# A change to a kernel

A Trainium2 kernel in Tile for eight cores. Each change is traced through the code before it is run; then its result is given, and at the end why.

## The inputs

From the reference program:

~~~python
D_MODEL = 1024
BATCH = 1
SEQ = 512
DEPTH = 2
N_META = 16
N_MIXERS = 2
EXPAND = 2
D_INNER = EXPAND * D_MODEL
RMS_EPS = 1e-6
N_RWKV_LAYERS = (DEPTH + 1) // 2
N_MLA_LAYERS = DEPTH // 2
RWKV_HEAD = 64
RWKV_HEADS = D_INNER // RWKV_HEAD
DECAY_LORA = 64
AAA_LORA = 64
RWKV_WIDTHS = (D_INNER, D_INNER, D_INNER, D_INNER, DECAY_LORA, AAA_LORA)
N_LERP = len(RWKV_WIDTHS)
RWKV_IN = sum(RWKV_WIDTHS)
GN_EPS = 64e-5
MLA_HEADS = 16
QK_NOPE = 128
QK_ROPE = 64
V_HEAD = 128
Q_LORA = 512
KV_LORA = 256
MLA_IN = Q_LORA + KV_LORA + QK_ROPE + D_INNER
ROPE_THETA = 10000.0
Q_BLOCK = 128
kernel_name = "hybrid_rwkv7_mla_meta_sandwich"
_drawn_inputs = setup_float32
def setup_float32(seed: int = 0) -> dict:
    key = jax.random.key(0)
    ks = jax.random.split(key, 24)
    f32 = jnp.float32
    nrm = lambda k, shape, s: jax.random.normal(k, shape, f32) * s
    NR, NM = N_RWKV_LAYERS, N_MLA_LAYERS
    return {
        "x": nrm(ks[0], (BATCH, SEQ, D_MODEL), 1.0),
        "meta_tokens": nrm(ks[1], (N_META, D_MODEL), 1.0),
        "norm_pre": 1.0 + nrm(ks[2], (DEPTH, D_MODEL), 0.02),
        "norm_post": 1.0 + nrm(ks[3], (DEPTH, D_MODEL), 0.02),
        "rwkv_mu": jax.random.uniform(ks[4], (NR, N_LERP, D_MODEL), f32),
        "rwkv_w_in": nrm(ks[5], (NR, D_MODEL, RWKV_IN), D_MODEL ** -0.5),
        "rwkv_w0": -2.0 + nrm(ks[6], (NR, D_INNER), 0.5),
        "rwkv_w2": nrm(ks[7], (NR, DECAY_LORA, D_INNER), 0.5 * DECAY_LORA ** -0.5),
        "rwkv_a0": nrm(ks[8], (NR, D_INNER), 0.1),
        "rwkv_a2": nrm(ks[9], (NR, AAA_LORA, D_INNER), 0.5 * AAA_LORA ** -0.5),
        "rwkv_k_k": 0.85 + nrm(ks[10], (NR, D_INNER), 0.05),
        "rwkv_k_a": 1.0 + nrm(ks[11], (NR, D_INNER), 0.05),
        "rwkv_r_k": nrm(ks[12], (NR, D_INNER), 0.1),
        "rwkv_ln_w": 1.0 + nrm(ks[13], (NR, D_INNER), 0.02),
        "rwkv_ln_b": nrm(ks[14], (NR, D_INNER), 0.02),
        "rwkv_w_out": nrm(ks[15], (NR, D_INNER, D_MODEL), D_INNER ** -0.5),
        "mla_w_in": nrm(ks[16], (NM, D_MODEL, MLA_IN), D_MODEL ** -0.5),
        "mla_q_norm": 1.0 + nrm(ks[17], (NM, Q_LORA), 0.02),
        "mla_w_q_up": nrm(ks[18], (NM, Q_LORA, MLA_HEADS * (QK_NOPE + QK_ROPE)), Q_LORA ** -0.5),
        "mla_kv_norm": 1.0 + nrm(ks[19], (NM, KV_LORA), 0.02),
        "mla_w_kv_up": nrm(ks[20], (NM, KV_LORA, MLA_HEADS * (QK_NOPE + V_HEAD)), KV_LORA ** -0.5),
        "mla_w_out": nrm(ks[21], (NM, D_INNER, D_MODEL), D_INNER ** -0.5),
    }
def setup_float32(seed=0):
    import zlib
    import numpy as np
    out = dict(_drawn_inputs(seed))
    spreads = {}
    factors = {'rwkv_k_k': 3.247,
     'rwkv_ln_w': 2.969,
     'mla_q_norm': 5.321,
     'mla_kv_norm': 3.479,
     'rwkv_ln_b': 3.634}
    for name, (base, spread) in spreads.items():
        noise = np.random.default_rng([zlib.crc32(name.encode()), seed]).standard_normal(out[name].shape)
        drawn = base * np.exp(spread * noise) if base else spread * noise
        out[name] = __import__('jax').numpy.asarray(drawn.astype(out[name].dtype))
    for name, factor in factors.items():
        out[name] = (out[name] * factor).astype(out[name].dtype)
    return out
def setup_inputs():
    return {k: jnp.asarray(v).astype(jnp.bfloat16) for k, v in setup_float32(0).items()}
~~~

## The kernel

This version passes the check below. Parts that the changes do not touch are left out, as marked.

~~~python
import math
import numpy as np
import ml_dtypes
import concourse.bass as bass
import concourse.tile as tile
from concourse import mybir
F = mybir.dt.float32
B = mybir.dt.bfloat16
U16 = mybir.dt.uint16
A = mybir.AluOpType
# ... lines 11 to 17 stand in the diff
        "rwkv_w0": (None, S8),
        "rwkv_w2": (None, None, S8),
        "rwkv_a0": (None, S8),
        "rwkv_a2": (None, None, S8),
        "rwkv_k_k": (None, S8),
        "rwkv_k_a": (None, S8),
        "rwkv_r_k": (None, S8),
        "rwkv_ln_w": (None, S8),
# ... lines 26 to 29 left out
def _consts():
    cols = {}
    parts = []
    off = 0
    def add(name, a):
        nonlocal off
        cols[name] = (off, a.shape[1])
# ... lines 37 to 53 left out
    add("cen", np.eye(128) - bd / 64.0)
    add("i64", np.eye(128)[:, :64] + np.eye(128)[:, 64:])
    ncol1 = off
    add("cmask", np.where(i[:, None] >= i[None, :], 0.0, -1e30))
    half = 32
    inv = np.exp(-math.log(10000.0) * np.arange(half, dtype=np.float32) / half)
    pos = np.arange(16, 528, dtype=np.float32)
    ang = pos[None, :] * inv[:, None]
# ... lines 62 to 74 stand in the diff
    cols, ncol1, big, pk = _consts()
    cdram = nc.inline_tensor(big, name="kconst")
    pkdram = nc.inline_tensor(pk, name="kropek")
    pid = nc.partition_id()
    from contextlib import ExitStack
    es = ExitStack()
    cp = es.enter_context(tc.sbuf_pool(name="cp", bufs=1))
    NC_ = big.shape[1]
    cst = cp.tile([128, NC_], B, name="cst")
    def C(name, lo=0, hi=None):
        o, w = cols[name]
        return cst[:, o + lo:o + (w if hi is None else hi)]
# ... lines 87 to 106 stand in the diff
    SY.dma_start(out=wl[:], in_=win[:, :, 8192:8320])
    wa2 = pp_.tile([128, 2, 256], B, name="wa2")
# ... lines 109 to 125 stand in the diff
    V.memset(epsc[:], 1e-6)
    dummy = cp.tile([128, 1], F, name="dummy")
    krz = cp.tile([128, 2, 528], B, name="krz")
    mwin = ins["mla_w_in"][0].rearrange("(k p) n -> p k n", p=128)
    wqu = ins["mla_w_q_up"][0].rearrange("(k p) (h c) -> p k h c", p=128, h=2)
    wq = cp.tile([128, 4, 2, 128], B, name="wq")
    wqr = cp.tile([128, 4, 2, 64], B, name="wqr")
    wqs = cp.tile([128, 4, 2, 64], B, name="wqs")
    for h in range(2):
        SY.dma_start(out=wq[:, :, h, :], in_=wqu[:, :, h, 0:128])
        SY.dma_start(out=wqr[:, :, h, :], in_=wqu[:, :, h, 128:192])
    wkv = cp.tile([128, 2, 2, 256], B, name="wkv")
    SY.dma_start(out=wkv[:], in_=ins["mla_w_kv_up"][0].rearrange("(k p) (h c) -> p k h c", p=128, h=2))
    pc = cp.tile([128, 116], F, name="pc")
    yt = cp.tile([128, 8, 2, 66], B, name="yt")
    with ExitStack() as p1:
        sp = p1.enter_context(tc.sbuf_pool(name="sp", bufs=1))
        ps = p1.enter_context(tc.psum_pool(name="ps", bufs=1))
        def pt(tag, bufs, shape=(128, 512), dt=F):
            return ps.tile(list(shape), dt, tag=tag, bufs=bufs, name=tag)
        pp = pt("pj", 2, (128, 128), B)
        PE.transpose(pp[:, 0:128], prow[:], ident)
        V.tensor_copy(out=pc[:, 14:78], in_=pp[:, 0:64])
        def late_params():
            pp = pt("pj", 2, (128, 128), B)
            PE.transpose(pp[:, 0:128], prob[:], ident)
            V.tensor_copy(out=pc[:, 0:14], in_=pp[:, 0:14])
            V.tensor_copy(out=pc[:, 78:84], in_=pp[:, 16:22])
            V.tensor_scalar(out=pc[:, 100:116], in0=pp[:, 22:38], scalar1=0.5, scalar2=None, op0=A.mult)
            V.tensor_scalar(out=pc[:, 84:88], in0=pc[:, 0:4], scalar1=0.5, scalar2=None, op0=A.mult)
            V.tensor_scalar(out=pc[:, 88:90], in0=pc[:, 6:8], scalar1=0.5, scalar2=None, op0=A.mult)
            V.tensor_scalar(out=pc[:, 90:92], in0=pc[:, 6:8], scalar1=-0.5, scalar2=1.0, op0=A.mult, op1=A.add)
            for m in range(2):
                V.tensor_scalar(out=rkb[:, m, :], in0=C("bd"), scalar1=pc[:, 8 + m:9 + m], scalar2=None, op0=A.mult)
# ... lines 160 to 311 stand in the diff
                V.tensor_scalar(out=lnk[:, m, 0:NT], in0=p2[:, 0:NT], scalar1=1e-24, scalar2=None, op0=A.max)
# ... lines 313 to 320 stand in the diff
            fm = [ht(f"fm_{n}", [128, 2, nch], F, bufs=2) for si, (o, nch, n) in enumerate(segs)]
            for si, (o, nch, n) in enumerate(segs):
                PO.memset(cc[si][:, :, :, 0:1], 0.0)
                for m in range(2):
                    for c in range(nch):
                        V.tensor_tensor_scan(out=cc[si][:, m, c, 1:n + 1], data0=ones[:, 0:n], data1=thw[:, m, o + c * n:o + (c + 1) * n], initial=0.0, op0=A.add, op1=A.add)
                mid = n // 2
                V.tensor_tensor(out=ce[si][:], in0=cc[si][:], in1=cc[si][:, :, :, mid:mid + 1].to_broadcast([128, 2, nch, n + 1]), op=A.subtract)
                SC.activation(out=Ep[si][:, :, :, 1:n + 2], in_=ce[si][:], func=AF.Exp, scale=-K0)
                SC.activation(out=En[si][:], in_=ce[si][:, :, :, 1:n + 1], func=AF.Exp, scale=K0)
# ... lines 331 to 340 stand in the diff
            Kt = [ht(f"Kt_{n}", [128, 2, nch, n], bufs=2) for si, (o, nch, n) in enumerate(segs)]
            for si, (o, nch, n) in enumerate(segs):
                def sg(t):
                    return t[:, :, o:o + nch * n].rearrange("p m (c n) -> p m c n", n=n)
                V.scalar_tensor_tensor(out=AR[si][:, :, :, 0, :], in0=sg(kr), scalar=-1.0, in1=Ep[si][:, :, :, 1:n + 1], op0=A.mult, op1=A.mult)
# ... lines 346 to 354 stand in the diff
                yield
            vb = ht("vb", [128, 2, 272], bufs=2)
# ... lines 357 to 366 stand in the diff
                V.tensor_tensor(out=bo[:, m, 0:NT], in0=p2[:, 0:NT], in1=vb[:, m, 0:NT], op=A.mult)
                yield
# ... lines 369 to 386 stand in the diff
            yield
        CH = [(0, 0, 0, 16, 0), (0, 1, 0, 128, 16), (0, 1, 1, 128, 144), (1, 0, 0, 128, 0), (1, 0, 1, 128, 128)]
        K = {}
        def chunk_gen(ci):
# ... lines 391 to 407 stand in the diff
                r0, r1 = 64 * q, 64 * q + 64
                p3 = pt("ch", 4, (128, 2, 2, 32))
                for m in range(2):
                    for b in blk:
                        PE.matmul(p3[b, 0, m, 0:bw], AR[r0:r1, m, c, 0, b], Bt[r0:r1, m, c, b], start=True, stop=True)
                        PE.matmul(p3[b, 1, m, 0:bw], Bt[r0:r1, m, c, b], AR[r0:r1, m, c, 0, b], start=True, stop=True)
                p1 = pt("ch", 4, (128, 2, 2, 128))
# ... lines 415 to 419 left out
            for q in range(2):
                r0, r1 = 64 * q, 64 * q + 64
# ... lines 422 to 445 left out
            def akv():
                pa = pt("ch", 4, (128, 4, 64))
                for q in range(2):
                    for m in range(2):
                        PE.matmul(pa[0:n, 2 * m + q, :], s2f[0:n, 2 * q + m, 0, 0:n], vtok[0:n, (2 * m + q) * 64:(2 * m + q + 1) * 64], start=True, stop=True)
                SC.copy(out=rhs[0:n, :, 1, :], in_=pa[0:n, :, :])
            side = [tok_copies, akv]
            lv = [b for b in (2, 4, 8, 16) if 2 * b <= n]
            for b in lv:
                px = pt("ch", 4, (128, 4, 32))
# ... lines 456 to 462 stand in the diff
                for k_ in blk:
                    PE.matmul(pq[k_, :, :, 0:bw], ident[k_, k_], TT[k_, :, :, 0:bw], start=True, stop=True)
                for h in range(4):
# ... lines 466 to 472 stand in the diff
                yield
# ... lines 474 to 487 stand in the diff
                        sc, sr = slice(32 * c_, 32 * c_ + 32), slice(32 * r_, 32 * r_ + 32)
                        PE.matmul(px[sr, h, :], s1f[sc, h, 0, sr], TT[sc, 0, h, :], start=True, stop=True)
                V.tensor_copy(out=x3[32:64], in_=px[32:64])
                SC.copy(out=x3[96:128], in_=px[96:128])
                yield
                for h in range(4):
                    PE.matmul(pq[32:64, 0, h, :], TT[32:64, 1, h, :], x3[32:64, h, :], start=True, stop=True)
                for h in range(4):
                    for c_, r_ in ((0, 1), (2, 3)):
                        sc, sr = slice(32 * c_, 32 * c_ + 32), slice(32 * r_, 32 * r_ + 32)
                        PE.matmul(pq[sc, 1, h, :], x3[sr, h, :], TT[sr, 1, h, :], start=True, stop=True)
                V.tensor_copy(out=T6[32:64, :, 0:32], in_=pq[32:64, 0, :, :])
                SC.copy(out=TF[64:96, :, 96:128], in_=pq[64:96, 1, :, :])
                V.tensor_copy(out=TF[0:32, :, 32:64], in_=pq[0:32, 1, :, :])
                yield
# ... lines 503 to 509 stand in the diff
                for h in range(4):
                    PE.matmul(pq[0:64, h, :], x6[64:128, h, :], TF[64:128, h, 64:128], start=True, stop=True)
                V.tensor_copy(out=TF[0:64, :, 64:128], in_=pq[0:64])
                yield
            while not d["v"]:
                yield
# ... lines 516 to 525 left out
            if not first:
# ... lines 527 to 539 left out
                MT = mt[ci - 1]
                for q in range(2):
                    V.tensor_tensor(out=MT[64 * q:64 * q + 64, :, 64 * q:64 * q + 64], in0=pm[64 * q:64 * q + 64], in1=C("i64")[64 * q:64 * q + 64].unsqueeze(1).to_broadcast([64, 2, 64]), op=A.add)
                yield
            K[ci] = dict(WU=WU, s1f=s1f, s2f=s2f, vtok=vtok, bkt=bkt, G=G)
        def tail_gen(ci):
            hf, si, c, n, to = CH[ci]
# ... lines 547 to 553 stand in the diff
                f = sp.tile([128, 2], F, tag="sf", bufs=2, name="sf")
                V.tensor_tensor(out=f[:], in0=fe, in1=d["fm"][si][:, :, c], op=A.mult)
                Sn = sp.tile([128, 2, 128], B, tag="S", bufs=2, name="Sn")
                V.tensor_scalar(out=Sn[:, 0, :], in0=pS[:, 0, :], scalar1=f[:, 0:1], scalar2=None, op0=A.mult)
                V.tensor_scalar(out=Sn[:, 1, :], in0=pS[:, 1, :], scalar1=f[:, 1:2], scalar2=None, op0=A.mult)
                state["S"] = Sn
            S = state["S"]
# ... lines 561 to 588 left out
            bo, gh = d["bo"], d["gh"]
            for m in range(2):
                V.scalar_tensor_tensor(out=yn[:, m, 0:n], in0=yn[:, m, 0:n], scalar=col(10 + m), in1=bo[:, m, to:to + n], op0=A.mult, op1=A.add)
                dst = yt[:, :, m, 0:2] if first else yt[:, 2 * ci - 2:2 * ci, m, 2:66]
# ... lines 593 to 595 left out
        done = set()
        def task(name, gen, ready):
            return dict(name=name, gen=gen, ready=ready, live=None)
        def load_gen():
            nonlocal wc, wg, wp, wout
            es_r.close()
            wp = es.enter_context(tc.sbuf_pool(name="wp", bufs=1, side="right", reuse_waits="tile"))
            wc = wp.tile([128, 8, 1024], B, name="wc")
            for i in range(2):
                SY.dma_start(out=wc[:, 4 * i:4 * i + 4, 0:832], in_=mwin[:, 4 * i:4 * i + 4, 0:832])
# ... lines 606 to 611 stand in the diff
                PO.tensor_copy(out=wc[:, :, 928 + 64 * d:960 + 64 * d], in_=wc[:, :, 768:800])
            yield
# ... lines 614 to 619 stand in the diff
            task("t3", lambda: tail_gen(3), lambda: {"c3", "t2", "p1"} <= done),
            task("t4", lambda: tail_gen(4), lambda: {"c4", "t3"} <= done),
# ... lines 622 to 634 stand in the diff
                    if not t["ready"]():
                        continue
                    t["live"] = t["gen"]()
                for _ in range(STEPS.get(t["name"], 1)):
                    try:
                        next(t["live"])
                    except StopIteration:
# ... lines 642 to 649 stand in the diff
        inc = cc.remote_dma_broadcast_einops(yr[:].rearrange("p r m t -> p r (m t)"), yt[:].rearrange("p s m t -> p s (m t)"), remote_sem=recv, rearrange="R P S F -> S P R F")
        cc.wait_inc(recv, inc, acquire=[yr[:]])
    with ExitStack() as p2:
        sp = p2.enter_context(tc.sbuf_pool(name="sp2", bufs=1, reuse_waits="tile"))
        ps = p2.enter_context(tc.psum_pool(name="ps2", bufs=1, reuse_waits="tile"))
        def pt(tag, bufs, shape=(128, 512), dt=F):
            return ps.tile(list(shape), dt, tag=tag, bufs=bufs, name=tag)
        def st(name, shape, dt=B, bufs=1, tag=None):
            return sp.tile(shape, dt, name=name, tag=tag or name, bufs=bufs)
        def cb(i, n, t):
# ... lines 660 to 669 stand in the diff
            ars(dummy[:], epsc[:], 1.0)
            pm = [pt("pg", 2, (128, 4, t)) for _ in range(2)]
            for n in range(8):
                for k in range(16):
                    PE.matmul(pm[n // 4][:, n % 4, :], w[:, k, n * 128:(n + 1) * 128], rhs(k), start=(k == 0), stop=(k == 15))
            mn = st(f"mn{li}", [128, 8, t], F)
            sq = st(f"msq{li}", [128, 8, t])
            pr = pt("po0", 1, (128, t))
# ... lines 678 to 697 left out
        pr = pt("po0", 1, (128, 66))
        for n in range(8):
            PE.matmul(pr[:], ones_b[:], sq1[:, n, :], start=(n == 0), stop=(n == 7))
        r1 = st("rr1", [128, 66], F)
# ... lines 702 to 706 left out
        pcs = [pt("pg", 2, (128, 4, 66)) for _ in range(2)]
        for n in (4, 5, 6, 7, 0, 1, 2, 3):
            for k in range(8):
                PE.matmul(pcs[n // 4][:, n % 4, :], wc[:, k, n * 128:(n + 1) * 128], u2[:, k, :], start=(k == 0), stop=(k == 7))
        csq = st("csq", [128, 6, 66])
        cg = st("cg", [128, 6, 66], F)
        cT = st("cT", [128, 7, 66])
# ... lines 714 to 720 stand in the diff
        prc = pt("po0", 1, (128, 2, 66))
        for n in range(2):
            PE.matmul(prc[:, 1, :], ones_b[:], csq[:, 4 + n, :], start=(n == 0), stop=(n == 1))
        for n in range(4):
            PE.matmul(prc[:, 0, :], ones_b[:], csq[:, n, :], start=(n == 0), stop=(n == 3))
# ... lines 726 to 728 left out
        V.tensor_tensor(out=cT[:, 4:6, :], in0=cg[:, 4:6, :], in1=rb(rc[:, 1, :], 2), op=A.mult)
        V.tensor_tensor(out=cT[:, 0:4, :], in0=cg[:, 0:4, :], in1=rb(rc[:, 0, :], 4), op=A.mult)
        cA = sp.tile([128, 8, 7, 66], B, name="cA")
        with tc.collective(replica_groups=GROUPS, shared_outs=[cA[:]], sems=1) as cc:
            (recv,) = cc.sems
            inc = cc.remote_dma_broadcast_einops(cA[:].rearrange("p r k t -> p r (k t)"), cT[:].rearrange("p k t -> p (k t)"), remote_sem=recv, repeat="R p f -> S p R f")
            cc.wait_inc(recv, inc, acquire=[cA[:]])
        wo2 = wp.tile([128, 16, 1024], B, tag="wo", name="wo2")
        PO.tensor_copy(out=wo2[0:1, :, 0:1], in_=cA[0:1, 0, 0, 0:16].unsqueeze(2))
# ... lines 738 to 780 left out
        V.tensor_tensor(out=qr[:], in0=qs[:, 0, :], in1=qs[:, 1, :], op=A.add)
# ... lines 782 to 788 left out
        scale = (128 + 64) ** -0.5
        def att_gen(i, h):
            nk = 128 * (i + 1)
            lo = 512 - nk
# ... lines 793 to 803 left out
            P = st("P", [128, 528], bufs=3)
# ... lines 805 to 824 left out
        live = []
# ... lines 826 to 835 left out
        with tc.collective(replica_groups=GROUPS, shared_outs=[orv[:]], sems=1) as cc:
            (recv,) = cc.sems
            inc = cc.remote_dma_broadcast_einops(orv[:].rearrange("p r m t -> p r (m t)"), ot[:].rearrange("p s m t -> p s (m t)"), remote_sem=recv, rearrange="R P S F -> S P R F")
            cc.wait_inc(recv, inc, acquire=[orv[:]])
        og = st("og", [128, 16, 64])
        V.tensor_tensor(out=og[:], in0=orv[:].rearrange("p r m t -> p (r m) t"), in1=gT[:], op=A.mult)
# ... lines 842 to 849 left out
        fa = wp.tile([64, 8, 1024], B, tag="wg", name="fa")
        with tc.collective(replica_groups=GROUPS, shared_outs=[fa[:]], sems=1) as cc:
            (recv,) = cc.sems
            inc = cc.remote_dma_broadcast_einops(fa[:], fb[:], remote_sem=recv, repeat="R p f -> S p R f")
            cc.wait_inc(recv, inc, acquire=[fa[:]])
        SY.dma_start(out=outs[0][0].rearrange("(r p) d -> p r d", p=64), in_=fa[:])
    es.close()
~~~

## The check

Each version is built for the chip and then run in the instruction-level simulator with its race detector on. The run must end, and the outputs must be finite and agree with the reference within bounds. A version can fail by a data race, a semaphore race, a deadlock, NaN or inf, wrong values, a read of memory that it has not written, or a refusal by the build. The simulator fills memory that was never written with NaN and refuses most reads of bytes that still belong to an earlier tile. Tile gives a tile its slot at its first write; tiles of one tag take their slots in the order in which the code first writes them, while other ready work may be reordered; a deadlock over slots is found when the kernel is built.

## Change 1, to the kernel above

~~~diff
--- before.py
+++ after.py
@@ -11,7 +11,6 @@
 AF = mybir.ActivationFunctionType
 AX = mybir.AxisListType
 GROUPS = [list(range(8))]
-DBG = None
 S8 = ("core_a", "core_b", "hbm")
 def input_shard_spec():
     return {
@@ -62,13 +61,21 @@
     add("cosq", np.tile(np.cos(ang), (4, 1)))
     add("sinq", np.tile(np.concatenate([-np.sin(ang), np.sin(ang)], axis=0), (2, 1)))
     big = np.concatenate(parts, axis=1).astype(ml_dtypes.bfloat16)
-    pk = np.zeros((8, 128, 2, 66), np.float32)
+    pk = np.zeros((8, 128, 4, 66), np.float32)
     for r in range(8):
         p = np.concatenate([2 * r + np.arange(2), 16 + 64 * r + np.arange(64)]).astype(np.float32)
         an = inv[:, None] * p[None, :]
-        pk[r, :, 0] = np.tile(np.cos(an), (4, 1))
-        pk[r, :, 1] = np.tile(np.concatenate([-np.sin(an), np.sin(an)], axis=0), (2, 1))
-    return cols, ncol1, big, pk.astype(ml_dtypes.bfloat16).reshape(8 * 128, 132)
+        pk[r, :, 2] = np.tile(np.cos(an), (4, 1))
+        pk[r, :, 3] = np.tile(np.concatenate([-np.sin(an), np.sin(an)], axis=0), (2, 1))
+        for c in range(66):
+            t = int(p[c])
+            cur = 71 + t if t < 16 else t - 16 - 63 * r
+            pk[r, cur, 0, c] = 1.0
+            pk[r, cur, 1, c] -= 1.0
+            if t > 0:
+                t -= 1
+                pk[r, 71 + t if t < 16 else t - 16 - 63 * r, 1, c] += 1.0
+    return cols, ncol1, big, pk.astype(ml_dtypes.bfloat16).reshape(8 * 128, 264)
 def kernel(tc: tile.TileContext, ins: dict, outs: list) -> None:
     nc = tc.nc
     V, SC, PE, PO, SY = nc.vector, nc.scalar, nc.tensor, nc.gpsimd, nc.sync
@@ -87,20 +94,18 @@
     ident = C("ident")
     es_r = ExitStack()
     pp_ = es_r.enter_context(tc.sbuf_pool(name="pp", bufs=1, side="right"))
-    xt = [pp_.tile([128, 1024], B, name=f"xt{i}") for i in range(5)]
+    xo = pp_.tile([128, 1024], B, name="xo")
+    selr = cp.tile([128, 264], B, name="selr")
+    SY.dma_start(out=xo[0:71, :], in_=ins["x"][0, bass.ds(pid * 63, 71), :])
+    SC.dma_start(out=xo[71:87, :], in_=ins["meta_tokens"][:, :])
+    SY.dma_start(out=selr[:], in_=pkdram[bass.ds(pid * 128, 128), :])
     prow = cp.tile([128, 128], B, name="prow")
     prob = cp.tile([128, 128], B, name="prob")
     V.memset(prow[:], 0.0)
     V.memset(prob[:], 0.0)
-    SY.dma_start(out=xt[1][:], in_=ins["x"][0, 0:128, :])
-    SY.dma_start(out=xt[0][0:16, :], in_=ins["meta_tokens"][:, :])
-    SY.dma_start(out=xt[2][:], in_=ins["x"][0, 128:256, :])
-    SC.dma_start(out=cst[:, 0:ncol1], in_=cdram[:, 0:ncol1])
     SC.dma_start(out=prow[48:64, :], in_=ins["norm_pre"][:, :].rearrange("s (k p) -> (s k) p", p=128))
     SC.dma_start(out=prow[0:48, :], in_=ins["rwkv_mu"][0].rearrange("s (k p) -> (s k) p", p=128))
-    pr = [("rwkv_w0", 0), ("rwkv_a0", 2), ("rwkv_k_k", 4), ("rwkv_k_a", 6), ("rwkv_r_k", 8), ("rwkv_ln_w", 10), ("rwkv_ln_b", 12)]
-    for nm, r in pr:
-        PO.dma_start(out=prob[r:r + 2, :], in_=ins[nm][0].rearrange("(m p) -> m p", p=128))
+    SC.dma_start(out=cst[:, 0:ncol1], in_=cdram[:, 0:ncol1])
     win = ins["rwkv_w_in"][0].rearrange("(k p) n -> p k n", p=128)
     wl = pp_.tile([128, 8, 128], B, name="wl")
     wsec = {s: pp_.tile([128, 8, 256], B, name=f"wsec{s}") for s in (3, 1, 0, 2)}
@@ -109,17 +114,17 @@
     V.memset(wa2[:], 0.0)
     SY.dma_start(out=wa2[0:64, 0, :], in_=ins["rwkv_w2"][0])
     SY.dma_start(out=wa2[64:128, 1, :], in_=ins["rwkv_a2"][0])
-    for s in (1, 0, 2, 3):
+    for s in (1, 0):
         SY.dma_start(out=wsec[s][:], in_=win[:, :, bass.ds(pid * 256 + 2048 * s, 256)])
-        if s in (1, 0):
-            i = 3 if s == 1 else 4
-            SY.dma_start(out=xt[i][:], in_=ins["x"][0, (i - 1) * 128:i * 128, :])
+    pr = [("rwkv_w0", 0), ("rwkv_a0", 2), ("rwkv_k_k", 4), ("rwkv_k_a", 6), ("rwkv_r_k", 8), ("rwkv_ln_w", 10), ("rwkv_ln_b", 12)]
+    for nm, r in pr:
+        SY.dma_start(out=prob[r:r + 2, :], in_=ins[nm][0].rearrange("(m p) -> m p", p=128))
+    for s in (2, 3):
+        SY.dma_start(out=wsec[s][:], in_=win[:, :, bass.ds(pid * 256 + 2048 * s, 256)])
     SY.dma_start(out=prob[16:20, :], in_=ins["mla_q_norm"][0].rearrange("(m p) -> m p", p=128))
     SY.dma_start(out=prob[20:22, :], in_=ins["mla_kv_norm"][0].rearrange("(m p) -> m p", p=128))
     SY.dma_start(out=prob[22:38, :], in_=ins["norm_post"][:, :].rearrange("s (k p) -> (s k) p", p=128))
     SY.dma_start(out=cst[:, ncol1:], in_=cdram[:, ncol1:])
-    ropek = cp.tile([128, 132], B, name="ropek")
-    SY.dma_start(out=ropek[:], in_=pkdram[bass.ds(pid * 128, 128), :])
     hT = cp.tile([128, 8, 66], B, name="hT")
     ones_b = cp.tile([128, 128], B, name="ones_b")
     epsc = cp.tile([128, 1], F, name="epsc")
@@ -160,152 +165,146 @@
         rkb = cp.tile([128, 2, 128], B, name="rkb")
         def col(i):
             return pc[:, i:i + 1]
-        t2 = [sp.tile([128, 2, 4, 32], B, name=f"t2_{i}") for i in range(3)]
-        t64 = [sp.tile([64, 4, 64], B, name=f"t64_{i}") for i in range(2)]
-        ttf = [sp.tile([128, 4, 128], B, name=f"ttf_{i}") for i in range(2)]
+        t2 = [sp.tile([128, 2, 4, 32], B, name=f"t2_{i}") for i in range(5)]
+        t64 = [sp.tile([64, 4, 64], B, name=f"t64_{i}") for i in range(4)]
+        ttf = [sp.tile([128, 4, 128], B, name=f"ttf_{i}") for i in range(4)]
         mt = [sp.tile([128, 2, 128], B, name=f"mt_{i}") for i in range(4)]
-        for i in range(3):
+        ones = ones_b
+        V.memset(ones[:], 1.0)
+        SC.activation(out=dummy[:], in_=epsc[:], func=AF.Abs_reciprocal_sqrt)
+        NR = 87
+        ss = sp.tile([128, 2], F, name="ss")
+        rs = sp.tile([128, 2], F, name="rs")
+        scr = pp_.tile([128, 1024], B, tag="tm", bufs=2, name="scr")
+        V.scalar_tensor_tensor(out=scr[0:NR, 0:512], in0=xo[0:NR, 0:512], scalar=1.0, in1=xo[0:NR, 0:512], op0=A.mult, op1=A.mult, accum_out=ss[0:NR, 0:1])
+        SC.activation(out=scr[0:NR, 512:1024], in_=xo[0:NR, 512:1024], func=AF.Square, accum_out=ss[0:NR, 1:2])
+        V.tensor_scalar(out=rs[0:NR, 0:1], in0=ss[0:NR, 0:1], scalar1=1.0 / 1024, scalar2=1e-6, op0=A.mult, op1=A.add)
+        SC.activation(out=rs[0:NR, 1:2], in_=ss[0:NR, 1:2], func=AF.Abs_reciprocal_sqrt, bias=rs[0:NR, 0:1], scale=1.0 / 1024)
+        dh = pp_.tile([128, 132], B, name="dh")
+        dl = pp_.tile([128, 132], B, name="dl")
+        V.tensor_scalar(out=dh[0:NR, :], in0=selr[0:NR, 0:132], scalar1=rs[0:NR, 1:2], scalar2=None, op0=A.mult)
+        V.scalar_tensor_tensor(out=dl[0:NR, :], in0=selr[0:NR, 0:132], scalar=rs[0:NR, 1:2], in1=dh[0:NR, :], op0=A.mult, op1=A.subtract)
+        uo = pp_.tile([128, 8, 66], F, name="uo")
+        dxo = pp_.tile([128, 8, 66], F, name="dxo")
+        for j, (k0, k1) in enumerate(((0, 3), (3, 6), (6, 8))):
+            nk = k1 - k0
+            pu = pt("ch", 4, (128, 3, 132))
+            for k in range(k0, k1):
+                PE.matmul(pu[:, k - k0, :], xo[0:NR, k * 128:(k + 1) * 128], dh[0:NR, :], start=True, stop=False)
+                PE.matmul(pu[:, k - k0, :], xo[0:NR, k * 128:(k + 1) * 128], dl[0:NR, :], start=False, stop=True)
+            pre = pc[:, 62 + k0:62 + k1].unsqueeze(2).to_broadcast([128, nk, 66])
+            V.tensor_tensor(out=dxo[:, k0:k1, :], in0=pu[:, 0:nk, 66:132], in1=pre, op=A.mult)
+            for k in range(k0, k1):
+                SC.activation(out=uo[:, k, :], in_=pu[:, k - k0, 0:66], func=AF.Copy, scale=col(62 + k))
+        XM = pp_.tile([128, 4, 8, 66], B, name="XM")
+        XL = pp_.tile([128, 2, 8, 66], B, name="XL")
+        LOM = pp_.tile([128, 66], B, name="LOM")
+        XS = [pp_.tile([128, 8, 8, 66], B, name=f"XS{s}") for s in range(4)]
+        LO = pp_.tile([128, 8, 66], B, name="LO")
+        def olerp(dst, s):
+            for k in range(8):
+                V.scalar_tensor_tensor(out=dst[:, k, :], in0=dxo[:, k, :], scalar=col(14 + s * 8 + k), in1=uo[:, k, :], op0=A.mult, op1=A.add)
+        def olerp_p(dst, s):
+            tm = pp_.tile([128, 8, 66], F, tag="tm", bufs=2, name="tm")
+            PO.tensor_tensor(out=tm[:], in0=dxo[:], in1=pc[:, 14 + s * 8:22 + s * 8].unsqueeze(2).to_broadcast([128, 8, 66]), op=A.mult)
+            PO.tensor_tensor(out=dst, in0=tm[:], in1=uo[:], op=A.add)
+        olerp(XM[:, 1], 1)
+        olerp(XL[:, 0], 4)
+        olerp(XL[:, 1], 5)
+        pl = pt("pj", 2)
+        for k in range(8):
+            PE.matmul(pl[0:64, 0:66], wl[:, k, 0:64], XL[:, 0, k, :], start=(k == 0), stop=(k == 7))
+        for k in range(8):
+            PE.matmul(pl[64:128, 0:66], wl[:, k, 64:128], XL[:, 1, k, :], start=(k == 0), stop=(k == 7))
+        SC.activation(out=LOM[0:64, :], in_=pl[0:64, 0:66], func=AF.Tanh)
+        SC.copy(out=LOM[64:128, :], in_=pl[64:128, 0:66])
+        olerp(XM[:, 0], 0)
+        with tc.collective(replica_groups=GROUPS, shared_outs=[t[:] for t in XS] + [LO[:]], sems=5) as cc:
+            def send(i, dst, src):
+                inc = cc.remote_dma_broadcast_einops(dst, src, remote_sem=cc.sems[i], repeat="R p f -> S p R f")
+                return lambda t: cc.wait_inc(cc.sems[i], inc, acquire=[t[:]])
+            def send_x(i, s):
+                return send(i, XS[s][:].rearrange("p r k t -> p r (k t)"), XM[:, s].rearrange("p k t -> p (k t)"))
+            w1 = send_x(0, 1)
+            olerp_p(XM[:, 2], 2)
+            wlo = send(1, LO[:], LOM[:])
+            w0 = send_x(2, 0)
+            olerp_p(XM[:, 3], 3)
+            w2 = send_x(3, 2)
+            w3 = send_x(4, 3)
+            w1(XS[1])
+            wlo(LO)
+            w0(XS[0])
+            w2(XS[2])
+            w3(XS[3])
+        for i in range(5):
             PO.tensor_copy(out=t2[i][:].rearrange("p a h t -> p (a h) t"), in_=C("i32").unsqueeze(1).to_broadcast([128, 8, 32]))
         for i in range(4):
             PO.memset(mt[i][:], 0.0)
-        for i in range(2):
+        for i in range(4):
             PO.memset(t64[i][:], 0.0)
             PO.memset(ttf[i][:], 0.0)
-        ones = ones_b
-        PO.memset(ones[:], 1.0)
-        ss = sp.tile([128, 5], F, name="ss")
-        rs = sp.tile([128, 5], F, name="rs")
-        scr = pp_.tile([128, 1024], B, tag="xs", bufs=2, name="scr")
-        scv = pp_.tile([128, 1024], B, tag="xs", bufs=2, name="scv")
-        V.memset(ss[:], 1.0)
-        for i in range(5):
-            n = 16 if i == 0 else 128
-            if i in (1, 3):
-                V.scalar_tensor_tensor(out=scv[0:n, :], in0=xt[i][0:n, :], scalar=1.0, in1=xt[i][0:n, :], op0=A.mult, op1=A.mult, accum_out=ss[0:n, i:i + 1])
-            else:
-                SC.activation(out=scr[0:n, :], in_=xt[i][0:n, :], func=AF.Square, accum_out=ss[0:n, i:i + 1])
-        diag = []
-        dlo = []
-        for (lo_, hi_) in ((0, 3), (3, 5)):
-            V.tensor_scalar(out=rs[:, lo_:hi_], in0=ss[:, lo_:hi_], scalar1=1.0 / 1024, scalar2=1e-6, op0=A.mult, op1=A.add)
-            SC.activation(out=rs[:, lo_:hi_], in_=rs[:, lo_:hi_], func=AF.Abs_reciprocal_sqrt)
-            for i in range(lo_, hi_):
-                n = 16 if i == 0 else 128
-                d = pp_.tile([128, 128], B, name=f"diag{i}")
-                dl = pp_.tile([128, 128], B, name=f"dlo{i}")
-                V.tensor_scalar(out=d[0:n, :], in0=ident[0:n, :], scalar1=rs[0:n, i:i + 1], scalar2=None, op0=A.mult)
-                V.scalar_tensor_tensor(out=dl[0:n, :], in0=ident[0:n, :], scalar=rs[0:n, i:i + 1], in1=d[0:n, :], op0=A.mult, op1=A.subtract)
-                diag.append(d)
-                dlo.append(dl)
-        wl2 = pp_.tile([128, 8, 128], B, name="wl2")
-        def scale_lora():
-            for s_ in range(2):
-                V.tensor_tensor(out=wl2[:, :, 64 * s_:64 * s_ + 64], in0=wl[:, :, 64 * s_:64 * s_ + 64], in1=pc[:, 14 + (4 + s_) * 8:14 + (5 + s_) * 8].unsqueeze(2).to_broadcast([128, 8, 64]), op=A.mult)
+        late_params()
+        for j in range(2):
+            ph = pt("pj", 2, (128, 4, 66))
+            for k in range(4):
+                PE.matmul(ph[:, k, :], xo[0:NR, (4 * j + k) * 128:(4 * j + k + 1) * 128], selr[0:NR, 0:66], start=True, stop=True)
+            SC.copy(out=hT[:, 4 * j:4 * j + 4, :], in_=ph[:])
         geps = sp.tile([128, 1], F, name="geps")
         PO.memset(geps[:], 64e-5)
         HALF = [
-            dict(T0=0, NT=272, toks=[(0, 0, 16), (1, 16, 128), (2, 144, 128)], segs=[(0, 1, 16), (16, 2, 128)]),
-            dict(T0=272, NT=256, toks=[(3, 0, 128), (4, 128, 128)], segs=[(0, 2, 128)]),
+            dict(T0=0, NT=272, reg=[(0, 16, 0, 8, 0, 2), (16, 272, 0, 4, 2, 66)], segs=[(0, 1, 16), (16, 2, 128)]),
+            dict(T0=272, NT=256, reg=[(0, 256, 4, 8, 2, 66)], segs=[(0, 2, 128)]),
         ]
-        ulast = sp.tile([128, 8, 1], F, name="ulast")
         Sst = sp.tile([128, 2, 128], B, tag="S", bufs=2, name="S0")
         PO.memset(Sst[:], 0.0)
         state = dict(S=Sst)
         K0 = math.exp(-0.5) * 0.5
         D = [None, None]
-        LB = {0: (1, 3, 5, 7), 1: (3, 5, 7), 2: (1, 3, 5, 7), 3: (1, 2, 3, 5, 6, 7)}
         def proj_gen(hf):
             H = HALF[hf]
             NT = H["NT"]
-            def ht(tag, shape, dt=B, bufs=1):
+            def ht(tag, shape, dt=B, bufs=2):
                 return (sp if tag[:2] in ("AR", "Bt", "Kt", "vb", "bo", "gh", "ys", "fe", "fm") else pp_).tile(shape, dt, tag=tag, bufs=bufs, name=f"{tag}{hf}")
-            uT = ht("uT", [128, 8, 274], F, bufs=2)
-            dx = ht("dx", [128, 8, 272], F, bufs=2)
-            ub = ht("ub", [128, 8, 272], bufs=2)
-            db = ht("db", [128, 8, 272], bufs=2)
-            if hf == 0:
-                PO.memset(uT[:, :, 1:2], 0.0)
-            else:
-                PO.tensor_copy(out=uT[:, :, 1:2], in_=ulast[:])
-            for k in range(8):
-                pu = pt("pj", 2)
-                for (ti, off, n) in H["toks"]:
-                    PE.matmul(pu[:, off:off + n], xt[ti][0:n, k * 128:(k + 1) * 128], diag[ti][0:n, 0:n], start=True, stop=False)
-                    PE.matmul(pu[:, off:off + n], xt[ti][0:n, k * 128:(k + 1) * 128], dlo[ti][0:n, 0:n], start=False, stop=True)
-                SC.activation(out=uT[:, k, 2:2 + NT], in_=pu[:, 0:NT], func=AF.Copy, scale=col(62 + k))
-                (V if hf == 0 else PO).tensor_tensor(out=dx[:, k, 0:NT], in0=uT[:, k, 1:1 + NT], in1=uT[:, k, 2:2 + NT], op=A.subtract)
-                if hf == 0:
-                    V.tensor_copy(out=ub[:, k, 0:NT], in_=uT[:, k, 2:2 + NT])
-                else:
-                    SC.activation(out=ub[:, k, 0:NT], in_=pu[:, 0:NT], func=AF.Copy, scale=col(62 + k))
-                PO.tensor_copy(out=db[:, k, 0:NT], in_=dx[:, k, 0:NT])
-                yield
-            if hf == 0:
-                scale_lora()
-                late_params()
-            if hf == 0:
-                PO.tensor_copy(out=ulast[:], in_=uT[:, :, 273:274])
-            def lerp_b(s, xs, k):
-                tm = ht("tm", [128, 272], F, bufs=2)
-                SC.activation(out=tm[:, 0:NT], in_=dx[:, k, 0:NT], func=AF.Copy, scale=col(14 + s * 8 + k))
-                PO.tensor_tensor(out=xs[:, k, 0:NT], in0=tm[:, 0:NT], in1=uT[:, k, 2:2 + NT], op=A.add)
-            def lerp(s):
-                xs = ht("xs", [128, 8, 272], bufs=2)
-                for k in range(8):
-                    if k in LB[s]:
-                        lerp_b(s, xs, k)
-                        continue
-                    V.scalar_tensor_tensor(out=xs[:, k, 0:NT], in0=dx[:, k, 0:NT], scalar=col(14 + s * 8 + k), in1=uT[:, k, 2:2 + NT], op0=A.mult, op1=A.add)
-                return xs
-            pl = pt("pj", 2)
-            for k in range(8):
-                PE.matmul(pl[:, 0:NT], wl[:, k, :], ub[:, k, 0:NT], start=(k == 0), stop=False)
-            for k in range(8):
-                PE.matmul(pl[:, 0:NT], wl2[:, k, :], db[:, k, 0:NT], start=False, stop=(k == 7))
-            lo = ht("lo", [128, 272])
-            SC.activation(out=lo[0:64, 0:NT], in_=pl[0:64, 0:NT], func=AF.Tanh)
-            SC.copy(out=lo[64:128, 0:NT], in_=pl[64:128, 0:NT])
-            yield
-            xk = lerp(1)
-            yield
+            def pmm(p, pairs):
+                for (a, b, r0, r1, c0, c1) in H["reg"]:
+                    for i, (w, x) in enumerate(pairs):
+                        PE.matmul(p[:, a:b], w, x[:, r0:r1, c0:c1], start=(i == 0), stop=(i == len(pairs) - 1))
+            def proj(s, m):
+                p = pt("pj", 2)
+                pmm(p, [(wsec[s][:, k, m * 128:(m + 1) * 128], XS[s][:, :, k, :]) for k in range(8)])
+                return p
             thw = ht("thw", [128, 2, 272], F)
             tha = ht("tha", [128, 2, 272], F)
             for m in range(2):
                 pz = pt("pj", 2)
-                PE.matmul(pz[:, 0:NT], wa2[:, 0, m * 128:(m + 1) * 128], lo[:, 0:NT], start=True, stop=True)
+                pmm(pz, [(wa2[:, 0, m * 128:(m + 1) * 128], LO[:])])
                 SC.activation(out=thw[:, m, 0:NT], in_=pz[:, 0:NT], func=AF.Tanh, bias=col(84 + m), scale=0.5)
                 pa = pt("pj", 2)
-                PE.matmul(pa[:, 0:NT], wa2[:, 1, m * 128:(m + 1) * 128], lo[:, 0:NT], start=True, stop=True)
+                pmm(pa, [(wa2[:, 1, m * 128:(m + 1) * 128], LO[:])])
                 SC.activation(out=tha[:, m, 0:NT], in_=pa[:, 0:NT], func=AF.Tanh, bias=col(86 + m), scale=0.5)
                 yield
-            def proj(s, m, xs):
-                p = pt("pj", 2)
-                for k in range(8):
-                    PE.matmul(p[:, 0:NT], wsec[s][:, k, m * 128:(m + 1) * 128], xs[:, k, 0:NT], start=(k == 0), stop=(k == 7))
-                return p
             gh = ht("gh", [128, 2, 272], F, bufs=2)
             def g_part():
-                xg = lerp(3)
-                yield
-                tg = ht("tg", [128, 2, 272], F)
+                tg = ht("tg", [128, 2, 272], F, 1)
                 for m in range(2):
-                    p = proj(3, m, xg)
+                    p = proj(3, m)
                     SC.activation(out=tg[:, m, 0:NT], in_=p[:, 0:NT], func=AF.Tanh, scale=0.5)
                     V.scalar_tensor_tensor(out=gh[:, m, 0:NT], in0=tg[:, m, 0:NT], scalar=1.0, in1=p[:, 0:NT], op0=A.add, op1=A.mult)
                     yield
             kr = ht("kr", [128, 2, 272], F)
-            sq = ht("sq", [128, 2, 272])
+            sq = ht("sq", [128, 2, 272], bufs=1)
             kp = ht("kp", [128, 2, 272], F)
             for m in range(2):
                 V.tensor_scalar(out=kp[:, m, 0:NT], in0=tha[:, m, 0:NT], scalar1=col(88 + m), scalar2=col(90 + m), op0=A.mult, op1=A.add)
                 PO.tensor_scalar(out=tha[:, m, 0:NT], in0=tha[:, m, 0:NT], scalar1=0.5, scalar2=0.5, op0=A.mult, op1=A.add)
             for m in range(2):
-                p = proj(1, m, xk)
+                p = proj(1, m)
                 SC.activation(out=sq[:, m, 0:NT], in_=p[:, 0:NT], func=AF.Square, scale=col(4 + m))
                 V.tensor_scalar(out=kr[:, m, 0:NT], in0=p[:, 0:NT], scalar1=col(4 + m), scalar2=None, op0=A.mult)
                 V.tensor_tensor(out=kp[:, m, 0:NT], in0=kp[:, m, 0:NT], in1=p[:, 0:NT], op=A.mult)
                 yield
-            lnk = ht("lnk", [128, 2, 272], F)
+            lnk = ht("lnk", [128, 2, 272], F, 1)
             for m in range(2):
                 p2 = pt("pj", 2)
                 PE.matmul(p2[:, 0:NT], C("bd"), sq[:, m, 0:NT], start=True, stop=True)
@@ -313,8 +312,8 @@
             SC.activation(out=lnk[:, :, 0:NT], in_=lnk[:, :, 0:NT], func=AF.Abs_reciprocal_sqrt)
             yield
             segs = H["segs"]
-            cc = [ht(f"cc_{n}", [128, 2, nch, n + 1], F) for si, (o, nch, n) in enumerate(segs)]
-            ce = [ht(f"ce_{n}", [128, 2, nch, n + 1], F) for si, (o, nch, n) in enumerate(segs)]
+            cc = [ht(f"cc_{n}", [128, 2, nch, n + 1], F, 1) for si, (o, nch, n) in enumerate(segs)]
+            ce = [ht(f"ce_{n}", [128, 2, nch, n + 1], F, 1) for si, (o, nch, n) in enumerate(segs)]
             Ep = [ht(f"Ep_{n}", [128, 2, nch, n + 2], F) for si, (o, nch, n) in enumerate(segs)]
             En = [ht(f"En_{n}", [128, 2, nch, n], F) for si, (o, nch, n) in enumerate(segs)]
             fe = [ht(f"fe_{n}", [128, 2, nch], F, bufs=2) for si, (o, nch, n) in enumerate(segs)]
@@ -331,10 +330,8 @@
                 SC.activation(out=fe[si][:].unsqueeze(3), in_=ce[si][:, :, :, n:n + 1], func=AF.Exp, scale=-K0)
                 SC.activation(out=fm[si][:].unsqueeze(3), in_=cc[si][:, :, :, n // 2:n // 2 + 1], func=AF.Exp, scale=-K0)
                 yield
-            xr = lerp(0)
-            yield
             V.tensor_tensor(out=kr[:, :, 0:NT], in0=kr[:, :, 0:NT], in1=lnk[:, :, 0:NT], op=A.mult)
-            bv_ = ht("thw", [128, 2, 272], F)
+            bv_ = ht("bv", [128, 2, 272], F, 1)
             PO.tensor_tensor(out=bv_[:, :, 0:NT], in0=kr[:, :, 0:NT], in1=tha[:, :, 0:NT], op=A.mult)
             AR = [ht(f"AR_{n}", [128, 2, nch, 2, n], bufs=2) for si, (o, nch, n) in enumerate(segs)]
             Bt = [ht(f"Bt_{n}", [128, 2, nch, n], bufs=2) for si, (o, nch, n) in enumerate(segs)]
@@ -346,9 +343,9 @@
                 V.tensor_tensor(out=Kt[si][:], in0=sg(kp), in1=En[si][:], op=A.mult)
                 PO.tensor_tensor(out=Bt[si][:], in0=sg(bv_), in1=En[si][:], op=A.mult)
             yield
-            rk = ht("rk", [128, 2, 272])
+            rk = ht("rk", [128, 2, 272], bufs=1)
             for m in range(2):
-                p = proj(0, m, xr)
+                p = proj(0, m)
                 for si, (o, nch, n) in enumerate(segs):
                     V.tensor_tensor(out=AR[si][:, m, :, 1, :], in0=p[:, o:o + nch * n].rearrange("p (c n) -> p c n", n=n), in1=Ep[si][:, m, :, 2:n + 2], op=A.mult)
                 V.tensor_tensor(out=rk[:, m, 0:NT], in0=p[:, 0:NT], in1=kp[:, m, 0:NT], op=A.mult)
@@ -357,10 +354,8 @@
             bo = ht("bo", [128, 2, 272], F, bufs=2)
             D[hf] = dict(AR=AR, Bt=Bt, Kt=Kt, vb=vb, bo=bo, gh=gh, fe=fe, fm=fm, g=False, v=False)
             yield
-            xv = lerp(2)
-            yield
             for m in range(2):
-                p = proj(2, m, xv)
+                p = proj(2, m)
                 SC.copy(out=vb[:, m, 0:NT], in_=p[:, 0:NT])
                 p2 = pt("pj", 2)
                 PE.matmul(p2[:, 0:NT], rkb[:, m, :], rk[:, m, 0:NT], start=True, stop=True)
@@ -369,18 +364,8 @@
             D[hf]["v"] = True
             yield from g_part()
             D[hf]["g"] = True
-            if DBG and hf == 0:
-                for nm, t in (("uT", uT), ("thw", thw), ("tha", tha), ("kr", kr), ("kp", kp), ("vb", vb), ("gh", gh), ("bo", bo)):
-                    DBG(nm, t)
         def side_gen():
             PO.memset(krz[:], 0.0)
-            hown = pp_.tile([66, 1024], B, tag="xs", bufs=2, name="hown")
-            SY.dma_start(out=hown[0:2, :], in_=ins["meta_tokens"][bass.ds(pid * 2, 2), :])
-            SY.dma_start(out=hown[2:66, :], in_=ins["x"][0, bass.ds(pid * 64, 64), :])
-            ph = pt("pj", 2, (128, 8, 66), B)
-            for k in range(8):
-                PE.transpose(ph[:, k, :], hown[:, k * 128:(k + 1) * 128], ident[0:66, 0:66])
-            V.tensor_copy(out=hT[:], in_=ph[:])
             for h in range(2):
                 PO.tensor_copy(out=wqs[:, :, h, 0:32], in_=wqr[:, :, h, 32:64])
                 PO.tensor_copy(out=wqs[:, :, h, 32:64], in_=wqr[:, :, h, 0:32])
@@ -391,17 +376,16 @@
             hf, si, c, n, to = CH[ci]
             d = D[hf]
             AR, Bt, Kt, vb = d["AR"][si], d["Bt"][si], d["Kt"][si], d["vb"]
-            pb = 2 if n == 16 else ci % 2
             first = n == 16
             bw = min(n, 32)
             blk = [slice(i * bw, (i + 1) * bw) for i in range(n // bw)]
-            def ct(tag, shape, dt=B, bufs=3):
+            def ct(tag, shape, dt=B, bufs=4):
                 return sp.tile(shape, dt, tag=f"{tag}_{n}", bufs=1 if first else bufs, name=tag)
             s1 = ct("s1", [128, 2, 2, 2, n])
             s2 = ct("s2", [128, 2, 2, 2, n])
             s1f = s1[:].rearrange("p q m a t -> p (q m) a t")
             s2f = s2[:].rearrange("p q m a t -> p (q m) a t")
-            TT = t2[pb]
+            TT = t2[ci]
             mk = C("m2").rearrange("p (a t) -> p a t", a=2)[0:n, :, 0:n].unsqueeze(1).to_broadcast([n, 2, 2, n])
             mb1 = C("mb1").bitcast(U16).rearrange("p (a t) -> p a t", a=2)[0:n, :, 0:bw].unsqueeze(2).to_broadcast([n, 2, 2, bw])
             for q in range(2):
@@ -456,7 +440,7 @@
                 for h in range(4):
                     for k_ in blk:
                         PE.matmul(px[k_, h, 0:bw], s1f[k_, h, 0, k_], TT[k_, 0, h, 0:bw], start=True, stop=True)
-                X = ct("X", [128, 4, 32], bufs=2)
+                X = ct("X", [128, 4, 32], bufs=4)
                 V.tensor_tensor(out=X[0:n, :, 0:bw], in0=px[0:n, :, 0:bw], in1=C(f"mb{b}")[0:n, 0:bw].unsqueeze(1).to_broadcast([n, 4, bw]), op=A.mult)
                 yield
                 pq = pt("ch", 4, (128, 2, 4, 32))
@@ -466,7 +450,7 @@
                     for k_ in blk:
                         PE.matmul(pq[k_, 0, h, 0:bw], TT[k_, 1, h, 0:bw], X[k_, h, 0:bw], start=False, stop=True, skip_group_check=True)
                         PE.matmul(pq[k_, 1, h, 0:bw], X[k_, h, 0:bw], TT[k_, 1, h, 0:bw], start=False, stop=True, skip_group_check=True)
-                TT = ct("TT", [128, 2, 4, 32], bufs=4)
+                TT = ct("TT", [128, 2, 4, 32], bufs=8)
                 SC.copy(out=TT[0:n, :, :, 0:bw], in_=pq[0:n, :, :, 0:bw])
                 if side and d["v"]:
                     side.pop(0)()
@@ -474,14 +458,14 @@
             if first:
                 TF = TT[:, 1]
             else:
-                T6, TF = t64[pb], ttf[pb]
+                T6, TF = t64[ci - 1], ttf[ci - 1]
                 for i in range(4):
                     s_ = slice(32 * i, 32 * i + 32)
                     PO.tensor_copy(out=TF[s_, :, s_], in_=TT[s_, 1, :, :])
                     if i < 2:
                         PO.tensor_copy(out=T6[s_, :, s_], in_=TT[s_, 0, :, :])
                 px = pt("ch", 4, (128, 4, 32))
-                x3 = ct("x3", [128, 4, 32], bufs=2)
+                x3 = ct("x3", [128, 4, 32], bufs=4)
                 pq = pt("ch", 4, (128, 2, 4, 32))
                 for h in range(4):
                     for c_, r_ in ((0, 1), (2, 3)):
@@ -503,7 +487,7 @@
                 px = pt("ch", 4, (128, 4, 64))
                 for h in range(4):
                     PE.matmul(px[64:128, h, :], s1f[0:64, h, 0, 64:128], T6[:, h, :], start=True, stop=True)
-                x6 = ct("x6", [128, 4, 64], bufs=2)
+                x6 = ct("x6", [128, 4, 64], bufs=4)
                 V.tensor_copy(out=x6[64:128], in_=px[64:128])
                 yield
                 pq = pt("ch", 4, (128, 4, 64))
@@ -547,7 +531,6 @@
             d = D[hf]
             k_ = K[ci]
             WU, s1f, s2f, vtok, bkt, G = (k_[x] for x in ("WU", "s1f", "s2f", "vtok", "bkt", "G"))
-            pb = 2 if n == 16 else ci % 2
             first = n == 16
             if not first:
                 pS, fe = state["pS"], state["fe"]
@@ -606,6 +589,9 @@
             wout = wp.tile([128, 16, 1024], B, tag="wo", name="wout")
             for i in range(4):
                 SY.dma_start(out=wout[:, 4 * i:4 * i + 4, :], in_=ins["rwkv_w_out"][0].rearrange("(k p) n -> p k n", p=128)[:, 4 * i:4 * i + 4, :])
+            wg = wp.tile([128, 8, 2048], B, tag="wg", name="wg")
+            for i in range(4):
+                SY.dma_start(out=wg[:, 2 * i:2 * i + 2, :], in_=mwin[:, 2 * i:2 * i + 2, 832:2880])
             PO.tensor_copy(out=wc[:, :, 832:896], in_=wc[:, :, 768:832])
             for d in range(2):
                 PO.tensor_copy(out=wc[:, :, 896 + 64 * d:928 + 64 * d], in_=wc[:, :, 800:832])
@@ -614,6 +600,7 @@
         wc = wg = wp = wout = None
         tasks = [
             task("p0", lambda: proj_gen(0), lambda: True),
+            task("p1", lambda: proj_gen(1), lambda: True),
             task("t0", lambda: tail_gen(0), lambda: "c0" in done and D[0]["g"]),
             task("t1", lambda: tail_gen(1), lambda: {"c1", "t0"} <= done),
             task("t2", lambda: tail_gen(2), lambda: {"c2", "t1"} <= done),
@@ -622,13 +609,12 @@
             task("c0", lambda: chunk_gen(0), lambda: D[0] is not None),
             task("c1", lambda: chunk_gen(1), lambda: D[0] is not None),
             task("c2", lambda: chunk_gen(2), lambda: D[0] is not None),
-            task("c3", lambda: chunk_gen(3), lambda: D[1] is not None and "c1" in done),
-            task("c4", lambda: chunk_gen(4), lambda: D[1] is not None and {"c2", "t1"} <= done),
-            task("p1", lambda: proj_gen(1), lambda: D[0] is not None),
+            task("c3", lambda: chunk_gen(3), lambda: D[1] is not None),
+            task("c4", lambda: chunk_gen(4), lambda: D[1] is not None),
             task("side", side_gen, lambda: "p1" in done),
             task("load", load_gen, lambda: "p1" in done),
         ]
-        STEPS = {"p1": 2, "p0": 2}
+        STEPS = {}
         while tasks:
             for t in list(tasks):
                 if t["live"] is None:
@@ -642,8 +628,6 @@
                         tasks.remove(t)
                         done.add(t["name"])
                         break
-        if DBG:
-            DBG("yt", yt)
     yr = cp.tile([128, 8, 2, 66], B, name="yr")
     with tc.collective(replica_groups=GROUPS, shared_outs=[yr[:]], sems=1) as cc:
         (recv,) = cc.sems
@@ -660,10 +644,6 @@
             return pc[:, i:i + n].unsqueeze(2).to_broadcast([128, n, t])
         def rb(r, n):
             return r.unsqueeze(1).to_broadcast([128, n, r.shape[-1]])
-        wg = wp.tile([128, 8, 2048], B, tag="wg", name="wg")
-        SC.copy(out=wg[0:1, :, 0:1], in_=yr[0:1, :, 0, 0:1])
-        for i in range(4):
-            SY.dma_start(out=wg[:, 2 * i:2 * i + 2, :], in_=mwin[:, 2 * i:2 * i + 2, 832:2880])
         def ars(dst, src, scale):
             SC.activation(out=dst, in_=src, func=AF.Abs_reciprocal_sqrt, bias=epsc[:], scale=scale)
         def out_proj(rhs, t, w, pb, hres, dsts, npc, li):
@@ -714,7 +694,7 @@
         kro = st("kro", [128, 2, 66], F)
         SC.activation(out=csq[:, 4:6, :], in_=pcs[1][:, 0:2, :], func=AF.Square)
         V.tensor_tensor(out=cg[:, 4:6, :], in0=pcs[1][:, 0:2, :], in1=cb(82, 2, 66), op=A.mult)
-        V.tensor_tensor(out=kro[:], in0=pcs[1][:, 2:4, :], in1=ropek[:].rearrange("p (a t) -> p a t", a=2), op=A.mult)
+        V.tensor_tensor(out=kro[:], in0=pcs[1][:, 2:4, :], in1=selr[:, 132:264].rearrange("p (a t) -> p a t", a=2), op=A.mult)
         V.tensor_tensor(out=cT[:, 6, :], in0=kro[:, 0, :], in1=kro[:, 1, :], op=A.add)
         SC.activation(out=csq[:, 0:4, :], in_=pcs[0][:], func=AF.Square)
         V.tensor_tensor(out=cg[:, 0:4, :], in0=pcs[0][:], in1=cb(78, 4, 66), op=A.mult)
~~~

### Trace

1. Hunks in order.
 - `DBG` is removed, both definition and uses.
 - `pk` becomes (8,128,4,66): select, difference, cos, sin.
 - The five `xt` tiles become `xo` (87 rows), and `selr` replaces `ropek`; the DMA order changes.
 - `t2`, `t64` and `ttf` grow to 5, 4 and 4 tiles.
 - Each core normalises and lerps 66 tokens. Five remote broadcasts fill `XS[0..3]` and `LO`, and `hT` comes from matmuls.
 - `proj_gen` reads `XS` through `reg`. The `ht` default becomes 2 buffers, but `tg`, `sq`, `lnk`, `cc`, `ce`, `bv`, `rk` keep 1.
 - Chunk buffers grow from 3 to 4, `TT` to 8, `X`, `x3`, `x6` to 4.
 - `wg` loads in `load_gen`.
 - `p1` is ready at once and sits second in the task list, `c3` and `c4` lose conditions, and `STEPS = {}`.

2. Does the selection table stay in bounds? `ins["x"][0, bass.ds(pid * 63, 71), :]` for r=7 covers 441..511. Token 16+64r+j maps to local row `t - 16 - 63 * r` = r+j: 0 at r=0,j=0 and 70 at r=7,j=63. The predecessor is r+j-1. At r=0,j=0 it is t=15, row 86, the last meta row. At t=0 only -1 is stored, so the difference is -u, matching the old zero column. Rows 0..86 are all written by the two DMAs. Closed.

3. Norm. `ss[0:NR, 0:1]` and `ss[0:NR, 1:2]` hold the half sums. `rs` column 0 is the first half/1024 + 1e-6, used as bias; the scale 1/1024 acts on the second half. The result is the full reciprocal root. `dl` restores the bf16 residue of `dh`. `pu` is 3*132*4 = 1584 bytes, inside one 2 KiB bank. Its groups open and close one after another, so the bank-wide clearing by a first matmul, as the Trainium skill's PSUM page states it, harms no open group. `col(62 + k)` lies in `pc[:, 14:78]`, copied earlier. Closed.

4. LoRA and lerps. `pl[0:64]` and `pl[64:128]` occupy different quadrants, so the second start does not clear the first half. `col(14 + s * 8 + k)` reaches 61 at s=5,k=7, the last mu row. `XM[:, s]` is paired with `XS[s]` and `wsec[s]`, the same section numbers as before. Each remote write has its own semaphore out of `sems=5`, and each is waited for before `proj_gen` reads. `LO` is waited for by `wlo(LO)`. Closed.

5. `reg`: half 0 has columns 0..16 from 8 cores × 2, then 16..272 from cores 0..3 × 64. Half 1 has 0..256 from cores 4..7 × 64. Counts 16, 256 and 256 agree with `NT`. Token order is right. The two groups in one bank run one after the other.

6. Space. The right pool by the old shapes is about 122112 bytes: `uT`, `dx`, `ub`, `db` alone take 52352. The new one is 71796 for the front part (`XS` 33792) plus 39312 for the `ht` tags, about 111108. The left side grows by 12288 in the printed tags plus some omitted chunk tags. Net growth is small, and the total cannot be formed because omitted lines hold some tiles. Left there.

7. Does closing the right pool come too early? `load` needs only `"p1" in done`. The segment loop yields per segment, so `p0` has one yield more than `p1`. When `p1` ends, `p0` has already made its call of that round and rests at the last yield of `g_part`; only `D[hf]["g"] = True` remains. No right-pool access follows. Closed.

8. The new interleaving of `p0` and `p1` needs a slot trace. Both are `lambda: True`, listed first, one step per round; no chunk is ready while `D[0]` and `D[1]` are both None. Single-slot tags are now shared by two live generators, and every projection takes a PSUM slot of `pt("pj", 2)`. Can a single SBUF slot be waited for while both `pj` slots are held?
 - Calls 1 and 2: `thw` and `tha` have two slots, so each `pj` tile is drained at once.
 - Call 3 of `p0`: `p = proj(1, m)` with m=0, PSUM tile a. `SC.activation(out=sq[:, m, 0:NT], in_=p[:, 0:NT], ...)` gives `sq` of `p0` the one slot. Tile a drains.
 - Call 3 of `p1`: tile b. Its `SC.activation(out=sq[...])` is the first write of another `sq` tile. `sq = ht("sq", [128, 2, 272], bufs=1)` has one slot, held by `p0`. Tile b cannot be released before this read.
 - Call 4 of `p0`: tile c, writes `sq[:, 1]` of `p0`, and drains.
 - Call 4 of `p1`: tile d takes the slot c left. Its write to `sq[:, 1]` also waits for the `sq` slot. Now b and d hold both `pj` slots.
 - Call 5 of `p0`: `p2 = pt("pj", 2)` then `PE.matmul(p2[:, 0:NT], C("bd"), sq[:, m, 0:NT], ...)`, tiles e and f. These are the last readers of `sq` of `p0`.

9. Could reordering free it? Tile e is first written after b and d in its tag, and that order is kept, so e waits for b or d. Those wait for `sq` of `p1`, which waits for `sq` of `p0`, which waits for the matmuls into e and f. Other ready work, such as `kr` and `kp` reading b and d, does not remove the `sq` read. The yields after each m (`V.tensor_tensor(out=kp...)` then `yield`) fix this order. The cycle is closed.

10. Was it absent before? The old `p1` had `lambda: D[0] is not None`. `D[0]` is set after all `sq` reads of `p0`, so `sq` of `p0` was free by then. The early start is what creates the cycle.

11. A second instance lies further on. After the segment loop `p1` leads by one step and writes `rk` (one slot) first. `p0`'s two `proj(0, m)` tiles then hold both `pj` slots waiting for `rk`. `p1`'s last `rk` read comes after its `proj(2, m)` tiles, which need `pj`. This is the same kind of cycle, met later.

12. `lnk` alone: `p1`'s write waits for `p0`'s `kr` times `lnk`, which needs no `pj` tile, so by itself it would resolve.

13. Later hunks. `TT = t2[ci]` uses indices 0..4, `t64[ci - 1]` and `ttf[ci - 1]` use 0..3, all allocated. `wg` is written once by four DMAs of 2 k-blocks each and read in phase two. `selr[:, 132:264]` holds the cos and sin rows formerly in `ropek`. These close.

14. Weighing: data, indices and remote receives trace as correct. The slot cycle of steps 8 and 9 does not depend on timing, since it rests on tag order and slot counts, and it is found while slots are assigned at the build. The forecast is a deadlock over the single `sq` slot and the two `pj` slots. The unformed space total is a lesser risk.

Verdict before the run: it deadlocks (chance of passing: 6 in 100).

### Result

The version deadlocked.

~~~text
concourse.bass_interp.DeadlockException: Deadlock detected!
Tile sq1_417 (needed by I-432, InstActivation from kernel.py::303) is waiting for a slot of tag 'sq' of pool 'pp' (bufs=1); all of that tag's slots are held by sq0_389.
Tile sf_2516 (needed by I-2517, InstTensorTensor from kernel.py::538) is waiting for a slot of tag 'sf' (without tag= or offset=, a tile's tag is its name) of pool 'sp' (bufs=2); all of that tag's slots are held by sf_2438, sf_2477.
Tile pj_468 (needed by I-469, InstMatmult from kernel.py::310) is waiting for a slot of tag 'pj' (without tag= or offset=, a tile's tag is its name) of pool 'ps' (bufs=2); all of that tag's slots are held by pj_423, pj_455.
If the tiles on a line above must be live at the same time, raise bufs= for their tag or give some of them another tag.
Core 0, ins I-433, InstTensorScalarPtr from kernel.py::304 deadlocked waiting for instruction I-432, InstActivation from kernel.py::303 to complete in instruction I-433
Core 0, ins I-434, InstTensorTensor from kernel.py::305 deadlocked waiting for instruction I-433, InstTensorScalarPtr from kernel.py::304 to start in instruction I-434
Core 0, ins I-465, InstTensorScalarPtr from kernel.py::304 deadlocked waiting for instruction I-464, InstActivation from kernel.py::303 to complete in instruction I-465
Core 0, ins I-466, InstTensorTensor from kernel.py::305 deadlocked waiting for instruction I-465, InstTensorScalarPtr from kernel.py::304 to start in instruction I-466
Core 0, ins I-470, InstTensorScalarPtr from kernel.py::311 deadlocked waiting for instruction I-469, InstMatmult from kernel.py::310 to complete in instruction I-470
Core 0, ins I-472, InstMatmult from kernel.py::310 deadlocked waiting for instruction I-469, InstMatmult from kernel.py::310 to start in instruction I-472
Core 0, ins I-473, InstTensorScalarPtr from kernel.py::311 deadlocked waiting for instruction I-472, InstMatmult from kernel.py::310 to complete in instruction I-473
[cut]
~~~

## Trying a fix

Steps 8 and 9 found it: `sq1_417` is `p1`'s `sq`, `sq0_389` is `p0`'s; `pj_423` and `pj_455` are tiles b and d, `pj_468` is e. Each generator needs its own slot; pairing `rk` onto `sq`'s two slots also mends step 11. The message is cut.

~~~diff
--- before.py
+++ after.py
@@ -294,5 +294,5 @@
                     yield
             kr = ht("kr", [128, 2, 272], F)
-            sq = ht("sq", [128, 2, 272], bufs=1)
+            sq = ht("sq", [128, 2, 272])
             kp = ht("kp", [128, 2, 272], F)
             for m in range(2):
@@ -344,5 +344,5 @@
                 PO.tensor_tensor(out=Bt[si][:], in0=sg(bv_), in1=En[si][:], op=A.mult)
             yield
-            rk = ht("rk", [128, 2, 272], bufs=1)
+            rk = ht("sq", [128, 2, 272])
             for m in range(2):
                 p = proj(0, m)
~~~

Both `sq` tiles get slots at once; both `rk` tiles take them after the `p2` matmuls, which precede them in `pj` order. Space is unchanged: two slots of 1088 bytes replace two tags of one. `lnk`, `cc`, `ce` and `bv` wait on readers that need no later `pj` tile; a waiting `tg` write holds only one `pj` slot. Left-out chunk lines and the untested broadcasts could still hide a fault, but passing looks likelier. Chance of passing: 73 in 100.

The patched version passed the check.

The run confirms that two shared `sq` slots remove the cycle; the patched version was not run on a chip. The patch cures the fault and keeps the early start of `p1`. Moving `rk` onto the tag `sq` was not tested alone, so its need rests on step 11. It gives up a separate `rk` slot: an `rk` tile's first write waits for an `sq` tile's last read. No further place needs mending.

## Why change 1 failed

The rule is in the stated Tile behaviour: a tile takes its slot at its first write, in written order within a tag, and a single-slot tag passes on only after its holder's last read. The kernel before the change also had one `sq` slot, but `p1` waited for `D[0] is not None`, and `D[0]` is set after those reads. `task("p1", lambda: proj_gen(1), lambda: True)` took that protection away. The `sf` line is likely downstream.

On a chip. The build stops while the instructions are being ordered, so no program exists and nothing reaches a chip.

The trace in hindsight. Steps 8 and 9 decided it. One detail of step 9 is false: it calls the `kr` and `kp` reads of b and d ready work. The message lists I-433 (`kr`) as waiting for I-432 to complete and I-434 (`kp`) as waiting for I-433, so these reads are stuck behind the `sq` write too. The conclusion of the step stands, since the `sq` read alone keeps the tiles held. Recounts agree: 1584 bytes for `pu`, 122112 bytes for the old right pool, 71796 plus 39312 for the new, 12288 for `t2`, `t64`, `ttf` and the printed chunk tags. That last figure leaves out `selr`, which is 264 bytes larger than the `ropek` it replaces on the left side. The patched version leaves the right pool's total as it was, and its pass settles that the space of step 6, which rested on left-out lines, suffices. The `rk` cycle of step 11 is supported by the code, but no run shows it by itself. Step 12 is borne out: `lnk` keeps its one slot in the patched version, which passed.

To carry over. When two generators are interleaved more closely than before, list each tag that both write and that has fewer slots than the tiles then live, and check whether the tiles held by the waiting writer can fill every slot that the holder's last reads of that tag still need.
